# A change to a kernel

A Trainium2 kernel in raw Bass. Each change is traced through the code before it is run; then its result is given, and at the end why.

## The inputs

From the reference program:

~~~python
D_MODEL = 1024
BATCH = 1
SEQ = 256
DEPTH = 2
GRID_W = 64
CTX_LEN = 256
NORM_EPS = 1e-6
ROPE_THETA = 10000.0
Q_BLOCK = 128
GDN_HEADS = 8
GDN_DK = 64
GDN_DV = 64
GDN_CONV = 5
GDN_CHUNK = 64
GDN_QK_W = GDN_HEADS * GDN_DK
GDN_V_W = GDN_HEADS * GDN_DV
MLA_HEADS = 8
MLA_NOPE = 64
MLA_ROPE = 32
MLA_V = 64
MLA_Q_LORA = 256
MLA_KV_LORA = 128
NA_HEADS = 8
NA_DIM = 64
NA_WIN_H = 8
NA_WIN_W = 16
NA_W = NA_HEADS * NA_DIM
GQA_HEADS = 8
GQA_KV_HEADS = 2
GQA_DIM = 64
D_FF = -(-(8 * D_MODEL) // (3 * 256)) * 256
EVEN_SPLITS = (2 * GDN_QK_W + GDN_V_W, GDN_V_W, 2 * GDN_HEADS, 2 * GDN_HEADS, MLA_Q_LORA, MLA_KV_LORA, MLA_ROPE)
ODD_SPLITS = (NA_W, NA_W, NA_W, GQA_HEADS * GQA_DIM, GQA_KV_HEADS * GQA_DIM, GQA_KV_HEADS * GQA_DIM)
IN_EVEN = sum(EVEN_SPLITS)
IN_ODD = sum(ODD_SPLITS)
MIX_EVEN = GDN_V_W + MLA_HEADS * MLA_V
MIX_ODD = NA_W + GQA_HEADS * GQA_DIM
N_EVEN = (DEPTH + 1) // 2
N_ODD = DEPTH // 2
HEAD_DIM = 64
ATTN_WIDTH = D_MODEL // 2
KV_HEADS = 2
def setup_inputs(seed=0):
    out = dict(first_inputs(seed))
    for name, value in second_inputs(seed + 1).items():
        if name != "x":
            out[name + "_2"] = value
    return out
def setup_inputs(seed=0):
    import zlib
    import numpy as np
    out = dict(_drawn_inputs(seed))
    spreads = {}
    factors = {'mla_q_norm': 4.703,
     'mla_kv_norm': 2.98,
     'na_rpb': 12.351,
     'gqa_q_norm': 4.458,
     'gqa_k_norm': 4.477,
     'conv_ln_b_2': 4.665,
     'gdn_out_norm': 2.921}
    for name, (base, spread) in spreads.items():
        noise = np.random.default_rng([zlib.crc32(name.encode()), seed]).standard_normal(out[name].shape)
        drawn = base * np.exp(spread * noise) if base else spread * noise
        out[name] = jnp.asarray(drawn.astype(out[name].dtype))
    for name, factor in factors.items():
        out[name] = (out[name] * factor).astype(out[name].dtype)
    return out
~~~

## The kernel

This version passes the check below. Parts that the changes do not touch are left out, as marked.

~~~python
from contextlib import ExitStack
from dataclasses import dataclass
import concourse.bass as bass
from concourse import mybir
import numpy as np
F32 = mybir.dt.float32
I32 = mybir.dt.int32
ALU = mybir.AluOpType
ACT = mybir.ActivationFunctionType
AX = mybir.AxisListType.X
P = 128
D = 1024
KT = D // P
S = 256
# ... lines 15 to 21 left out
HEADS = 8
# ... lines 23 to 29 left out
def columns(width, start=0):
# ... lines 31 to 38 left out
def pack_tiles(w, tiles, rows=None):
# ... lines 40 to 134 left out
    same = (i // CHUNK) == (j // CHUNK)
# ... lines 136 to 144 left out
        for lv in range(6):
# ... lines 146 to 179 left out
    at, out = 0, {}
# ... lines 181 to 210 left out
        self.sem, self.n = sem, 0
    def reserve(self, k):
        b = self.n
        self.n += k
        return b
# ... lines 216 to 219 left out
class Plan:
    ENGINES = ("sync", "gpsimd", "scalar", "vector", "tensor")
    def __init__(self, nc, ctx, const_at, vector_at, n_blocks):
# ... lines 223 to 230 left out
        self.psum = ctx.enter_context(nc.psum_tensor("banks", [P, 8, 512], F32))
# ... lines 232 to 236 left out
    def sbuf(self, name, n, dt=F32):
        return self.ctx.enter_context(self.nc.sbuf_tensor(name, [P, n], dt))[:, :]
    def counter(self, name):
        if name not in self.counters:
            self.counters[name] = Counter(self.ctx.enter_context(self.nc.semaphore(name)))
        return self.counters[name]
    def c(self, name):
        at, n = self.const_at[name]
        return self.const[:, at:at + n]
    def v(self, name):
        at, n = self.vector_at[name]
        return self.vec[:, at:at + n]
    def bank(self, n, width=512):
        return self.psum[:, n, 0:width]
# ... lines 251 to 275 left out
def matmul_stage(K, n_m, n_k, rhs, T, evac, deps, who=None, k_ready=None, rows=None, banks=(0, 1, 2, 3), squares=False):
# ... lines 277 to 279 left out
    after = []
# ... lines 281 to 323 left out
    K.add(tensor=tensor, scalar=taker("scalar"), vector=sum_squares if squares else taker("vector"))
# ... lines 325 to 330 left out
def token_stage(K, n_k, width, lhs, n_t, evac, deps, banks=(0, 1, 2, 3)):
# ... lines 332 to 346 left out
    K.add(tensor=tensor, scalar=scalar)
# ... lines 348 to 351 left out
    sg = {c: K.counter(c) for c in counts}
    at = {c: sg[c].reserve(x) for c, x in counts.items()}
# ... lines 354 to 381 left out
    K.add(scalar=scalar, tensor=tensor, vector=vector)
# ... lines 383 to 405 left out
    K.add(scalar=scalar, tensor=tensor, vector=vector)
    return applied, ap, [(applied, ap + KT)]
def root_table(K):
    K.add(scalar=lambda act: act.activation(K.spare, K.c("eps"), ACT.Sqrt))
def modulated_norm(K, h, T, lo, gain, shift, out, deps, src_ready=None, beside=None, spread_bank=4):
    shifted = K.counter("shifted")
    b = shifted.reserve(KT)
    halves = range(lo // S, 2) if T == T2 or lo else range(2)
# ... lines 414 to 431 left out
    K.add(scalar=scalar)
    return (lambda k: [(shifted, b + k + 1)]), [(shifted, b + KT)]
def residual(K, h, T, lo, y, gain, deps):
    halves = range(lo // S, 2)
# ... lines 436 to 449 left out
class Modulation:
    def __init__(self, K, layer, n, silu, mod, product_bank, turned_bank, row=None, split=None, first_bank=None):
        self.K, self.layer, self.n, self.silu, self.mod = K, layer, n, silu, mod
        self.banks, self.split, self.first_bank = (product_bank, turned_bank), split or KT, first_bank
        self.sig = [K.counter(x) for x in ("mod_product", "mod_kept", "mod_turned", "mod_added")]
        self.at = [x.reserve(m) for x, m in zip(self.sig, (KT, 2 if split else 1, 1, 1))]
# ... lines 456 to 458 left out
        self.row = K.root[:, self.at[1] % 2, :] if row is None else row
    def reserve(self, lo, hi):
        for k in range(lo, hi):
            self.first.append(self.K.next_blocks(16, (self.sig[0], self.at[0] + k + 1)))
    def after(self, i):
        return [(self.sig[i], self.at[i] + (KT, 1 if self.split == KT else 2, 1, 1)[i])]
    def keep_first(self, act):
        act.wait_ge(self.sig[0].sem, self.at[0] + self.split)
        act.activation(self.row, self.K.bank(self.first_bank), ACT.Copy).then_inc(self.sig[1].sem, 1)
# ... lines 468 to 482 left out
    def keep(self, act):
# ... lines 484 to 486 left out
        act.activation(self.row, self.K.bank(self.banks[0]), ACT.Copy).then_inc(self.sig[1].sem, 1)
# ... lines 488 to 492 left out
    def add(self, dve):
        need(dve, self.after(2))
        bias = self.K.v("b_mod").rearrange("p (l n j m) -> p l n j m", l=2, n=3, j=4)[:, self.layer, self.n]
        two = self.K.bank(self.banks[1]).rearrange("p (m j c x) -> p j m c x", m=4, j=4, c=2)[:, :, :, :, 0]
        out = self.mod[:, self.layer, 16 * self.n:16 * self.n + 16, :].rearrange("p (j m) c -> p j m c", j=4)
        dve.tensor_tensor(out=out, in0=two, in1=bc(bias, 3, 2), op=ALU.add).then_inc(self.sig[3].sem, 1)
def first_norm(K, h, piece, gains, gain, shift, out, tokens_ready, rest_of_constants):
    counts = {"squared": KT, "summed": 1, "rooted": 1, "row_inverses": 1, "n_unit": KT, "n_gains": 1, "n_by_scalar": KT // 2, "n_by_vector": KT // 2}
    sg = {n: K.counter(n) for n in counts}
    at = {n: sg[n].reserve(c) for n, c in counts.items()}
    r = K.inverse[:, 0, :]
    halves = lambda k: [(out[:, k, hf * S:hf * S + S], gain(k, hf), shift(k, hf)) for hf in range(2)]
# ... lines 505 to 517 left out
        act.activation(r, K.bank(5), ACT.Sqrt, bias=K.c("eps"), scale=1.0 / D).then_inc(sg["rooted"].sem, 1)
# ... lines 519 to 541 left out
    K.add(tensor=tensor, scalar=scalar, vector=vector)
# ... lines 543 to 549 left out
    K.add(vector=vector)
# ... lines 551 to 559 left out
def attention_stage(K, rounds, outs, deps, buf, beside=None):
# ... lines 561 to 563 left out
    sg = {x: K.counter(x) for x in names}
    at = {x: sg[x].reserve(c) for x, c in names.items()}
# ... lines 566 to 579 left out
        ins = eng.tensor_copy(o, ps) if by[i] else eng.activation(o, ps, ACT.Copy)
# ... lines 581 to 633 left out
    def scalar(act):
# ... lines 635 to 641 left out
        for r in range(len(rounds) + 1):
# ... lines 643 to 647 left out
            if r and r % 4 == 0:
# ... lines 649 to 652 left out
                act.activation(spread, K.bank(7), ACT.Copy).then_inc(sg["inverses_kept"].sem, 1)
# ... lines 654 to 676 left out
    K.add(tensor=tensor, scalar=scalar, vector=vector)
    return [(sg["group_out"], at["group_out"] + len(outs))]
def rope_stage(K, items, rot, T, deps, tmp):
# ... lines 680 to 682 left out
    def tensor(pe):
        need(pe, deps)
        for i, (x, lo, hi, *_) in enumerate(items):
            if i >= 2:
                pe.wait_ge(done.sem, e + i - 1)
            pe.matmul(K.psum[lo:hi, 4 + i % 2, 0:T], rot[lo:hi, lo:hi], x, start=True, stop=True).then_inc(turned.sem, 1)
# ... lines 689 to 699 left out
    K.add(tensor=tensor, vector=vector)
    return [(done, e + n)]
class TokenProjection:
# ... lines 703 to 705 left out
    def __init__(self, K, x, n_k, token_sums, weight_sums, y, k_ready, groups, ahead=1, half=1, turned=(5, 6, 7, 3), junk=None, sets_free=(), banks=None, behind=None):
        self.K, self.n, self.k_ready, self.groups = K, n_k // 2, k_ready, groups
# ... lines 708 to 711 left out
        self.bank = {i: K.bank(b) for i, b in (banks or self.BANK).items()}
        n = self.n
        counts = {"f_weights": n, "f_tokens": len(groups), "f_products": n + 5, "f_first": 1, "f_quarters": 4}
        self.sg = {c: K.counter(c) for c in counts}
        self.at = {c: self.sg[c].reserve(x) for c, x in counts.items()}
# ... lines 717 to 732 left out
    def add_weights(self, dve, p, name="vector"):
        K, sg = self.K, self.sg
# ... lines 735 to 746 left out
        dve.tensor_tensor(out=t4, in0=b21, in1=t2, op=ALU.subtract).then_inc(sg["f_weights"].sem, 1)
    def add_tokens(self, dve, g, name="vector"):
# ... lines 749 to 756 left out
        dve.tensor_tensor(out=s4, in0=a12, in1=s2, op=ALU.subtract).then_inc(self.sg["f_tokens"].sem, 1)
    def tile(self, k):
        return self.K.bank(self.turned[k // 2])[:, k % 2 * S:k % 2 * S + S]
    def product(self, pe, p, i):
        K, n = self.K, self.n
# ... lines 762 to 775 left out
        return pe.matmul(self.bank[i], left, b, start=(p == 0), stop=(p == n - 1))
# ... lines 777 to 802 left out
                mm = pe.transpose(self.tile(k)[:, half * P:half * P + P], self.y[:, 2 * half + k // 4, k % 4 * P:k % 4 * P + P], self.K.c("ident"))
# ... lines 804 to 809 left out
    def take_first(self, act):
        need(act, [self.final(1)])
        act.activation(self.y[:, 0], self.bank[1], ACT.Copy).then_inc(self.sg["f_first"].sem, 1)
    def roots(self, act):
        sg, y = self.sg, self.y
        sums, partial, root = self.K.token_sum, self.K.token_partial, self.K.token_root[:, 0:2]
# ... lines 816 to 825 left out
    def scale_second(self, act):
        sg, y, inverse = self.sg, self.y, self.K.token_inverse[:, 0:2]
        need(act, [self.hit("row_inverses", 2)])
        act.activation(y[:, 1], y[:, 1], ACT.Copy, scale=inverse[:, 0:1]).then_inc(sg["taken_out_by_scalar"].sem, 1)
    def combine(self, dve):
        sg, y, bank = self.sg, self.y, self.bank
        sums, partial = self.K.token_sum, self.K.token_partial
# ... lines 833 to 850 left out
        sg, y = self.sg, self.y
# ... lines 852 to 877 left out
        K = self.K
        K.add(tensor=tensor, scalar=self.norm, vector=vector)
# ... lines 880 to 884 left out
class ContextKeys:
    def __init__(self, K, u, gk, gv):
        self.K, self.u, self.gk, self.gv = K, u, gk, gv
        self.made = K.counter("products")
        self.at = self.made.reserve(2)
# ... lines 890 to 908 left out
    def take_early(self, act):
        out = self.out
        act.wait_ge(self.made.sem, self.at + 1)
        act.activation(self.gk[:, 0, 0:S], self.K.bank(0, S), ACT.Copy).then_inc(out.sem, 1)
# ... lines 913 to 920 left out
    def late_keys(self):
        K = self.K
        made, out = K.counter("products"), K.counter("taken_out_by_scalar")
        m, o = made.reserve(1), out.reserve(1)
        def scalar(act):
            act.wait_ge(made.sem, m + 1)
            act.activation(self.gk[:, 0, S:], K.bank(7, S), ACT.Copy).then_inc(out.sem, 1)
        K.add(tensor=lambda pe: self.keys(pe, S, K.bank(7)).then_inc(made.sem, 1), scalar=scalar)
        return [(out, o + 1)]
    def late_values(self, banks_free):
        K = self.K
# ... lines 932 to 942 left out
        K.add(tensor=tensor, scalar=scalar)
# ... lines 944 to 946 left out
        self.K, self.piece, self.u = K, piece, R.u.rearrange("p (k n) -> p k n", k=KT)
# ... lines 948 to 951 left out
        banks = {1: 0, 2: 1, 3: 2, 4: 4, 5: 5, 6: 6, 7: 7}
# ... lines 953 to 965 left out
        K, a, b, u, piece = self.K, self.a, self.b, self.u, self.piece
        a.reserve_tail()
        counts = {"squared": KT, "summed": 1, "rooted": 1, "n_unit": KT, "shifted": KT}
        sg = {c: K.counter(c) for c in counts}
        at = {c: sg[c].reserve(x) for c, x in counts.items()}
# ... lines 971 to 1067 left out
        K.add(tensor=tensor, scalar=scalar, vector=vector)
# ... lines 1069 to 1072 left out
        self.K, self.wide, self.u = K, wide, R.u.rearrange("p (k n) -> p k n", k=KT)
# ... lines 1074 to 1090 left out
        K, a, b, u, n = self.K, self.a, self.b, self.u, self.a.n
        a.reserve_tail()
        counts = {"squared": KT, "summed": 1, "rooted": 1, "applied": KT, "shifted": KT}
        sg = {c: K.counter(c) for c in counts}
        at = {c: sg[c].reserve(x) for c, x in counts.items()}
# ... lines 1096 to 1098 left out
        banks = {1: [a.hit("f_first", 1)], 2: [a.hit("f_quarters", 1)], 3: [a.hit("f_quarters", 4)]}
# ... lines 1100 to 1154 left out
        K.add(tensor=tensor, scalar=scalar, vector=vector)
        return (lambda k: [hit("shifted", k + 1)]), *b.done()
class QuarterPairs:
    H = KT // 2
    def __init__(self, K, u, n_pairs, token_sums, sums, quarters, first_out):
        self.K, self.u, self.n, self.n_groups = K, u, n_pairs, n_pairs // 2
        self.t, self.s, self.z, self.p1 = token_sums, sums, quarters, first_out
        counts = {"f_weights": n_pairs, "f_tokens": 4, "f_products": n_pairs, "f_first": self.n_groups, "f_quarters": self.n_groups, "f_gate": self.n_groups, "f_hidden": self.n_groups}
        self.sg = {c: K.counter(c) for c in counts}
        self.at = {c: self.sg[c].reserve(x) for c, x in counts.items()}
# ... lines 1165 to 1177 left out
        before, last = self.hit("f_quarters", self.n_groups - 1), self.hit("f_quarters", self.n_groups)
# ... lines 1179 to 1181 left out
    def add_weights(self, dve, p):
        K = self.K
# ... lines 1184 to 1193 left out
        dve.tensor_tensor(out=s4, in0=a12, in1=s2, op=ALU.subtract).then_inc(self.sg["f_weights"].sem, 1)
# ... lines 1195 to 1198 left out
    def add_tokens(self, dve, k_ready):
# ... lines 1200 to 1202 left out
        dve.tensor_tensor(out=t3, in0=u[:, H:, P:2 * P], in1=u[:, 0:H, P:2 * P], op=ALU.subtract).then_inc(added.sem, 1)
        dve.tensor_tensor(out=t1, in0=u[:, 0:H, P:2 * P], in1=u[:, 0:H, 0:P], op=ALU.subtract).then_inc(added.sem, 1)
        need(dve, [self.hit("f_tokens", 2)])
        dve.tensor_tensor(out=t2, in0=u[:, H:, P:2 * P], in1=t1, op=ALU.subtract).then_inc(added.sem, 1)
        need(dve, [self.hit("f_tokens", 3)])
        dve.tensor_tensor(out=t4, in0=u[:, H:, 0:P], in1=t2, op=ALU.subtract).then_inc(added.sem, 1)
    def product(self, pe, p, i, k_ready=None):
        K, H = self.K, self.H
# ... lines 1211 to 1245 left out
    def take_first(self, act, g):
# ... lines 1247 to 1249 left out
        act.activation(self.p1, self.outs(g)[1], ACT.Copy).then_inc(self.sg["f_first"].sem, 1)
    def combine(self, dve, g):
# ... lines 1252 to 1258 left out
        step(dve.tensor_tensor(out=z[:, 1:4:2], in0=z[:, 4:6], in1=bc(o[5], 1, 2), op=ALU.add))
# ... lines 1260 to 1264 left out
    tiles = lambda g: hidden[:, 2 * g:2 * g + 2, :].rearrange("p f n -> p (f n)").rearrange("p (q n) -> p q n", q=4)
# ... lines 1266 to 1291 left out
    K.add(tensor=lambda pe: made.products(pe, k_ready), scalar=scalar, vector=vector)
# ... lines 1293 to 1297 left out
    tiles = lambda g: hidden[:, 4 * g:4 * g + 4, :].rearrange("p f n -> p (f n)")
# ... lines 1299 to 1320 left out
    K.add(tensor=lambda pe: made.products(pe, k_ready), scalar=scalar, vector=vector)
    return down, made.banks_free()
class WideFeedForward:
    H = KT // 2
    def __init__(self, K, u, n_f, hidden, token_sums, sums, quarters, first_out):
        self.K, self.u, self.n = K, u, n_f
# ... lines 1327 to 1339 left out
    def add_weights(self, dve, p):
# ... lines 1341 to 1348 left out
        dve.tensor_tensor(out=s3, in0=a11, in1=a21, op=ALU.subtract)
        step(dve.tensor_tensor(out=s1, in0=a21, in1=a22, op=ALU.add))
        step(dve.tensor_tensor(out=s2, in0=s1, in1=a11, op=ALU.subtract))
        dve.tensor_tensor(out=s4, in0=a12, in1=s2, op=ALU.subtract).then_inc(sg["f_weights"].sem, 1)
# ... lines 1353 to 1356 left out
    def run(self, k_ready, others_ready, second_half, meanwhile, down):
# ... lines 1358 to 1361 left out
        def tensor(pe):
            def product(p, i):
# ... lines 1364 to 1374 left out
                for k in range(H):
                    if p == 0 and i in (1, 2):
                        need(pe, k_ready(k if i == 1 else H + k))
                    elif p == 0 and i == 3:
# ... lines 1379 to 1400 left out
        def scalar(act):
            for p in range(n):
# ... lines 1403 to 1405 left out
                act.activation(self.p1, self.outs(p)[1], ACT.Copy).then_inc(sg["f_first"].sem, 1)
# ... lines 1407 to 1409 left out
        def vector(dve):
# ... lines 1411 to 1414 left out
            dve.tensor_tensor(out=t3, in0=u[:, H:, S:], in1=u[:, 0:H, S:], op=ALU.subtract).then_inc(sg["f_tokens"].sem, 1)
            dve.tensor_tensor(out=t1, in0=u[:, 0:H, S:], in1=u[:, 0:H, 0:S], op=ALU.subtract).then_inc(sg["f_tokens"].sem, 1)
            dve.wait_ge(sg["f_tokens"].sem, at["f_tokens"] + 2)
            dve.tensor_tensor(out=t2, in0=u[:, H:, S:], in1=t1, op=ALU.subtract).then_inc(sg["f_tokens"].sem, 1)
            dve.wait_ge(sg["f_tokens"].sem, at["f_tokens"] + 3)
            dve.tensor_tensor(out=t4, in0=u[:, H:, 0:S], in1=t2, op=ALU.subtract).then_inc(sg["f_tokens"].sem, 1)
            self.add_weights(dve, 1)
            meanwhile["vector"](dve)
            for p in range(n):
# ... lines 1424 to 1427 left out
                elif p:
                    dve.wait_ge(sg["f_hidden"].sem, at["f_hidden"] + p // 2)
                step(dve.tensor_tensor(out=z[:, 0:5:4], in0=bc(self.p1, 1, 2), in1=o["2,6"], op=ALU.add))
                step(dve.tensor_tensor(out=z[:, 5], in0=z[:, 4], in1=o[7], op=ALU.add))
                step(dve.tensor_tensor(out=z[:, 1:4:2], in0=z[:, 4:6], in1=bc(o[5], 1, 2), op=ALU.add))
# ... lines 1433 to 1457 left out
                return ap.rearrange(f"p ({' '.join(names)}) -> p {' '.join(names)}", **{x: y for x, y in zip(names, shape)})
        raise ValueError(f"no room for {shape}: {[(r[0].shape, r[1]) for r in self.regions]}")
def bc(ap, axis, n):
    ap = ap.unsqueeze(axis)
# ... lines 1462 to 1474 stand in the diff
    order = ((0, 1), (1, 0))
    halves = (slice(0, 64), slice(64, 128))
    level = K.c("levels").rearrange("p (l n) -> p l n", n=64)
    within = K.c("within").rearrange("p (d n) -> p d n", d=2)
    beyond = K.c("beyond").rearrange("p (d n) -> p d n", d=2)
    heads = lambda n: K.bank(n).rearrange("p (h n) -> p h n", n=64)
    nat = lambda m: m.rearrange("p (i q n) -> p q i n", i=4, q=2)
    state = lambda j, u, n: B["states"][u][(2 * j + n) % 3]
    tile = lambda j, u: pairs[j][u][1]
    cols = lambda j, u: slice(tile(j, u) * P, tile(j, u) * P + P)
    def at_head(m, h):
        return m[:, 4 * (h % 2) + h // 2, :]
    def coef(m):
        return bc(m.rearrange("p (q i) -> p q i", q=2), 3, 64)
    def tensor(pe):
        need(pe, deps)
        def grams(j):
            for g in range(2):
                t = tile(j, g) * P
                for p in range(2):
                    for x, right in enumerate((kT, qT)):
                        for i in range(4):
                            for n in range(2):
                                c = slice(t + 64 * n, t + 64 * n + 64)
                                o = K.psum[halves[n], 4 + 2 * g + p, 256 * x + 64 * i:256 * x + 64 * i + 64]
                                mm = pe.matmul(o, kT[halves[p], i, c], right[halves[p], i, c], start=True, stop=True)
                mm.then_inc(gram_made.sem, 1)
        def rows(j):
            for u in range(2):
                pe.wait_ge(sg["g_a"].sem, at["g_a"] + per["g_a"] * j + u + 1)
# ... lines 1505 to 1517 stand in the diff
            for u, (d, t) in enumerate(pairs[j]):
                for h in range(HEADS):
                    p, i = h % 2, h // 2
                    s = 4 * p + i
                    mm = pe.matmul(K.bank(4 + u)[halves[p], i * P:i * P + P], G["egc"][:, d, t, s:s + 1].to_broadcast([P, 64]), K.c("ident"), start=True, stop=True)
                mm.then_inc(sg["g_spread"].sem, 1)
        def levels(j):
            for lv in range(1, 6):
                for u in range(2):
# ... lines 1527 to 1535 stand in the diff
                elif lv == 3 and j == 1:
                    pe.wait_ge(sg["g_qd"].sem, at["g_qd"] + per["g_qd"] * j + 2)
                    grams(2)
                if lv == 4:
                    if j == 1:
                        pe.wait_ge(gram_out.sem, go + 4)
                    fills[j].product(pe, 0, 1)
                elif lv == 5:
                    fills[j].product(pe, 1, 3)
                for u in range(2):
# ... lines 1546 to 1560 stand in the diff
                pe.wait_ge(gram_out.sem, go + 4)
            for u in range(2):
                ke = C[u].rearrange("p h n -> p (h n)")
                pe.wait_ge(sg["g_keys"].sem, at["g_keys"] + per["g_keys"] * j + u + 1)
                pe.wait_ge(sg["g_y"].sem, at["g_y"] + per["g_y"] * j + 10 + u + 1)
# ... lines 1566 to 1577 stand in the diff
            pe.wait_ge(sg["g_uw_out"].sem, at["g_uw_out"] + per["g_uw_out"] * j + 2)
            for n in range(2):
                for u in range(2):
                    if n:
                        pe.wait_ge(sg["g_state"].sem, at["g_state"] + per["g_state"] * j + u + 1)
                    elif j:
                        pe.wait_ge(sg["g_state"].sem,
                                   at["g_state"] + per["g_state"] * (j - 1) + 2 + u + 1)
                    c, st = halves[order[u][n]], state(j, u, n)
                    for h in range(HEADS):
                        p, i = h % 2, h // 2
                        w = W[u][halves[p], i, 64 * order[u][n]:64 * order[u][n] + 64]
                        mm = pe.matmul(K.psum[c, 4 + p, 64 * i:64 * i + 64], w, st[halves[p], i, :], start=True, stop=True)
                    mm.then_inc(sg["g_vp"].sem, 1)
                if n == 0 and j + 1 < NP:
                    rows(j + 1)
                fills[j].product(pe, 4 + 2 * n, 5 + 2 * n)
                for u in range(2):
                    pe.wait_ge(sg["g_new"].sem, at["g_new"] + per["g_new"] * j + 2 * n + u + 1)
                    c = halves[order[u][n]]
                    for h in range(HEADS):
                        p, i = h % 2, h // 2
                        mm = pe.matmul(K.psum[halves[p], 2 * u, 64 * i:64 * i + 64], kd[u][c, 64 * h:64 * h + 64], U[u][c, 64 * h:64 * h + 64], start=True, stop=True)
                    mm.then_inc(sg["g_su"].sem, 1)
                fills[j].product(pe, 5 + 2 * n, 6 + 2 * n)
        def outputs(j):
            o = lambda u, n, p, i: K.psum[halves[p], 4 + 2 * u + n, 64 * i:64 * i + 64]
            for u in range(2):
# ... lines 1606 to 1608 left out
                for n in range(2):
                    for h in range(HEADS):
                        p, i = h % 2, h // 2
                        mm = pe.matmul(o(u, n, p, i), U[u][halves[n], 64 * h:64 * h + 64], at_head(QK[u], h)[halves[n]], start=(i == 0), stop=False, skip_group_check=True)
                mm.then_inc(sg["g_intra"].sem, 1)
            for u in range(2):
                pe.wait_ge(sg["g_intra"].sem, at["g_intra"] + per["g_intra"] * j + u + 1)
                for n in range(2):
                    st = state(j, u, order[u].index(n))
                    for h in range(HEADS):
                        p, i = h % 2, h // 2
                        mm = pe.matmul(o(u, n, p, i), st[halves[p], i, :], QD[u][halves[p], i, 64 * n:64 * n + 64], start=False, stop=True, skip_group_check=True)
                mm.then_inc(sg["g_o"].sem, 1)
        grams(0)
# ... lines 1623 to 1629 stand in the diff
            solve(j)
# ... lines 1631 to 1637 stand in the diff
            for g in range(2):
                act.wait_ge(gram_made.sem, gm + j + g + 1)
                for x in range(2):
                    ins = act.activation(B["gram"][tile(j, g) % 2][x].rearrange("p (q i) n -> p q (i n)", q=2), K.psum[:, 4 + 2 * g:6 + 2 * g, 256 * x:256 * x + 256], ACT.Copy)
                ins.then_inc(gram_out.sem, 1)
        def decays(j):
# ... lines 1644 to 1652 stand in the diff
                    act.wait_ge(sg["g_prod"].sem,
                                at["g_prod"] + per["g_prod"] * j + 2 * (lv - 1) + u + 1)
                    act.activation(PR[u], heads(2 * u), ACT.Copy).then_inc(sg["g_prod_out"].sem, 1)
# ... lines 1656 to 1668 stand in the diff
            for u, (d, t) in enumerate(pairs[j]):
                if j:
                    pool.wait_ge(sg["g_qk"].sem, at["g_qk"] + per["g_qk"] * (j - 1) + u + 1)
                pool.tensor_tensor(out=E[u], in0=bc(within[:, d], 1, 8), in1=bc(G["g"][:, t, 8 * d:8 * d + 8], 2, 64), op=ALU.mult).then_inc(sg["g_a"].sem, 1)
        sources(0)
        for j in range(NP):
            for lv in range(6):
                for u, (d, t) in enumerate(pairs[j]):
                    if lv == 0:
                        pool.wait_ge(sg["g_c"].sem, at["g_c"] + per["g_c"] * j + u + 1)
# ... lines 1679 to 1694 stand in the diff
                            pool.wait_ge(sg["g_su"].sem,
                                         at["g_su"] + per["g_su"] * (j - 1) + 2 + u + 1)
                        pool.tensor_tensor(out=nat(kd[u]), in0=nat(ktok[:, t, :]), in1=coef(G["ekd"][:, d, t, :]), op=ALU.mult)
            for u, (d, t) in enumerate(pairs[j]):
                pool.wait_ge(sg["g_level"].sem, at["g_level"] + per["g_level"] * j + 10 + u + 1)
                ke = C[u].rearrange("p h n -> p (h n)")
                pool.tensor_tensor(out=nat(ke), in0=nat(ktok[:, t, :]), in1=coef(G["egc"][:, d, t, :]), op=ALU.mult).then_inc(sg["g_keys"].sem, 1)
            if j + 1 < NP:
                sources(j + 1)
    def vector(dve):
        step = K.in_turn(dve, "vector")
        need(dve, deps)
        ident = bc(K.c("ident64"), 1, 8)
        def exponents(j, u):
            d, t = pairs[j][u]
            dve.wait_ge(sg["g_rows"].sem, at["g_rows"] + per["g_rows"] * j + u + 1)
            step(dve.tensor_tensor(out=E[u], in0=heads(2 * u + 1), in1=bc(G["gcb"][:, d, t, :], 2, 64), op=ALU.subtract))
            dve.tensor_tensor(out=E[u], in0=E[u], in1=bc(beyond[:, d], 1, 8), op=ALU.add).then_inc(sg["g_e"].sem, 1)
        def coupling(j, u):
# ... lines 1714 to 1736 stand in the diff
                    if lv == 1:
                        dve.wait_ge(sg["g_spread"].sem,
                                    at["g_spread"] + per["g_spread"] * j + u + 1)
                        dve.tensor_tensor(out=QD[u].rearrange("p i n -> p (i n)"), in0=K.bank(4 + u), in1=qT[:, :, cols(j, u)], op=ALU.mult).then_inc(sg["g_qd"].sem, 1)
                    elif lv == 2:
                        dve.tensor_tensor(out=QK[u], in0=B["gram"][tile(j, u) % 2][1], in1=E[u], op=ALU.mult).then_inc(sg["g_qk"].sem, 1)
        def scan(j):
            for n in range(2):
                for u, (d, t) in enumerate(pairs[j]):
                    if n:
                        dve.wait_ge(sg["g_state"].sem, at["g_state"] + per["g_state"] * j + u + 1)
                    elif j:
                        dve.wait_ge(sg["g_state"].sem,
                                    at["g_state"] + per["g_state"] * (j - 1) + 2 + u + 1)
                    step(dve.tensor_tensor(out=state(j, u, n + 1), in0=state(j, u, n), in1=bc(G["gl"][:, order[u][n], 2 * t + d, :], 2, 64), op=ALU.mult))
                for u in range(2):
                    c = halves[order[u][n]]
                    dve.wait_ge(sg["g_vp"].sem, at["g_vp"] + per["g_vp"] * j + 2 * n + u + 1)
                    dve.tensor_tensor(out=nat(U[u][c]), in0=nat(U[u][c]), in1=K.psum[c, 4:6, 0:256].rearrange("p q (i n) -> p q i n", i=4), op=ALU.subtract).then_inc(sg["g_new"].sem, 1)
                if j + 1 < NP:
# ... lines 1757 to 1767 left out
            for u in range(2):
                dve.wait_ge(sg["g_o"].sem, at["g_o"] + per["g_o"] * j + u + 1)
                o = K.psum[:, 4 + 2 * u:6 + 2 * u, 0:256].rearrange("p n (i c) -> p i n c", i=4)
# ... lines 1771 to 1779 left out
        first_level(0)
        for j in range(NP):
            levels(j)
            scan(j)
            if j + 1 < NP:
                first_level(j + 1)
    K.add(tensor=tensor, scalar=scalar, vector=vector, gpsimd=gpsimd)
    return [(sg[n], at[n] + per[n] * NP) for n in ("g_o_out", "g_uw_out")] + fills[-1].after(3)
def even_projections(K, R, u, k_ready, qkvT, gate, qd, kvd, kpe, ktok, vtok, pads, conv, narrow, low_squares):
# ... lines 1789 to 1807 left out
    def tensor(pe):
# ... lines 1809 to 1822 left out
        def key_rows():
            pe.wait_ge(sg["e_narrow"].sem, at["e_narrow"] + 1)
            for t in range(4):
                mm = pe.matmul(K.psum[64:96, 6, t * P:t * P + P], narrow[:, t, :], K.c("ident"), start=True, stop=True)
            mm.then_inc(sg["e_spread"].sem, 1)
        def cumulate():
# ... lines 1829 to 1833 left out
            pe.matmul(sums[:, 64:128], K.c("halves"), flat, start=True, stop=True)
# ... lines 1835 to 1837 left out
        def unit_sum(i):
# ... lines 1839 to 1841 left out
            elif i == 3:
                pe.wait_ge(sg["e_factors"].sem, at["e_factors"] + 1)
                pe.wait_ge(sg["e_diff"].sem, at["e_diff"] + 1)
            elif i >= 4:
                pe.wait_ge(sg["e_root"].sem, at["e_root"] + i - 3)
            pe.matmul(sum_bank(i), K.c("halves"), K.square[:, i % 2], start=True, stop=True).then_inc(sg["e_sum"].sem, 1)
        def turn(i):
# ... lines 1849 to 1852 left out
            elif i == 4:
# ... lines 1854 to 1858 left out
            for m in range(4):
                t = i % 4
                mm = pe.transpose(turn_bank(i)[:, m * P:m * P + P], src[:, m, t * P:t * P + P], K.c("ident"))
# ... lines 1862 to 1867 left out
        for f in range(NF - 1):
# ... lines 1869 to 1871 left out
            elif f == 2:
# ... lines 1873 to 1884 left out
    def scalar(act):
        def take(f):
            act.wait_ge(sg["e_product"].sem, at["e_product"] + f + 1)
            ps = K.bank(f % 4)
            if f < 12:
                if f >= 2:
                    act.wait_ge(sg["e_conv"].sem, at["e_conv"] + f - 1)
                ins = act.activation(pads[f % 2][:, :, 2:2 + S], ps.rearrange("p (s n) -> p s n", s=2), ACT.Copy)
            elif f < 15:
                ins = act.activation(qd[:, f - 12, :] if f < 14 else kvd[:, 0, :], ps, ACT.Copy)
# ... lines 1895 to 1902 left out
        def turn_out(i):
            act.wait_ge(sg["e_turned"].sem, at["e_turned"] + i + 1)
            act.activation((vtok if i < 4 else ktok)[:, i % 4, :], turn_bank(i), ACT.Copy).then_inc(sg["e_turn_out"].sem, 1)
        act.wait_ge(sg["e_cleared"].sem, at["e_cleared"] + 1)
        act.wait_ge(sg["e_gates"].sem, at["e_gates"] + 1)
        act.activation(narrow, ab[:, :, 64:96], ACT.Copy).then_inc(sg["e_narrow"].sem, 1)
# ... lines 1909 to 1917 left out
        for f in range(NF - 1):
# ... lines 1919 to 1929 left out
            if f == 2:
                act.wait_ge(sg["e_spread"].sem, at["e_spread"] + 1)
                act.activation(kpe[64:96, :], K.psum[64:96, 6, :], ACT.Copy).then_inc(sg["e_key"].sem, 1)
            elif f == 4:
# ... lines 1934 to 1958 left out
    def vector(dve):
# ... lines 1960 to 1991 left out
        dve.tensor_tensor(out=x[:, :, 0:16], in0=ab[:, :, 0:16], in1=bc(R.rows[:, 16:32], 1, 4), op=ALU.add).then_inc(sg["e_shifted"].sem, 1)
# ... lines 1993 to 1996 left out
        dve.scalar_tensor_tensor(out=g, in0=soft[:, :, 0:16], scalar=-1.0, in1=bc(ea, 1, 4), op0=ALU.mult, op1=ALU.mult).then_inc(sg["e_decay"].sem, 1)
# ... lines 1998 to 2002 left out
        dve.tensor_tensor(out=diff, in0=diff, in1=strength, op=ALU.subtract).then_inc(sg["e_diff"].sem, 1)
# ... lines 2004 to 2032 left out
def output_norm(K, O, gate, deps):
# ... lines 2034 to 2038 left out
    def tensor(pe):
        for i in range(4):
            pe.wait_ge(squared.sem, sq + i + 1)
            pe.matmul(K.bank(4 + i), K.c("halves"), squares[i], start=True, stop=True).then_inc(summed.sem, 1)
# ... lines 2043 to 2060 left out
def even_mixer(K, R, u, k_ready, mod_pieces):
    T = T2
# ... lines 2063 to 2070 left out
    B = {"ktok": ya.get(4, 512), "vtok": ya.get(4, 512)}
# ... lines 2072 to 2119 left out
def latent_up(K, qd, kvd, kpe, q, k, values, tmp, deps, banks_free, normalise):
# ... lines 2121 to 2129 left out
    def tensor(pe):
# ... lines 2131 to 2138 left out
        for h in range(HEADS):
# ... lines 2140 to 2145 left out
            if h == 2:
                need(pe, banks_free)
                pe.matmul(K.psum[64:96, 4, 0:S], K.c("rot_mla")[64:96, 64:96], kpe[64:96, lat], start=True, stop=True).then_inc(sg["l_key_turned"].sem, 1)
# ... lines 2149 to 2160 left out
    def scalar(act):
        for h in range(HEADS):
            act.wait_ge(sg["l_products"].sem, at["l_products"] + h + 1)
            act.activation(q[0:96, h, :], K.psum[0:96, h % 4, :], ACT.Copy, scale=96 ** -0.5).then_inc(sg["l_taken"].sem, 1)
        for m in range(4):
            act.wait_ge(sg["l_products"].sem, at["l_products"] + HEADS + m + 1)
            act.activation(k[0:64, 2 * m, :], K.bank(m)[0:64], ACT.Copy)
            act.activation(k[0:64, 2 * m + 1, :], K.bank(m)[64:128], ACT.Copy).then_inc(sg["l_taken"].sem, 1)
        act.wait_ge(sg["l_products"].sem, at["l_products"] + 13)
        for t in range(4):
            act.activation(values[:, t], K.bank(t), ACT.Copy).then_inc(sg["l_taken"].sem, 1)
# ... lines 2172 to 2191 left out
    def gpsimd(pool):
        pool.wait_ge(sg["l_key"].sem, at["l_key"] + 1)
        pool.dma_start(k[64:96], bc(kpe[64:96, :], 1, HEADS)).then_inc(spread.sem, 16)
# ... lines 2195 to 2207 left out
def head_norms(K, gq, gk, scaled_gain, tmp, squares_made):
# ... lines 2209 to 2214 left out
    def sums(pe):
# ... lines 2216 to 2218 left out
        pe.matmul(K.bank(6), K.c("halves"), K.inverse[:, 1], start=True, stop=True).then_inc(sg["h_sums"].sem, 1)
# ... lines 2220 to 2291 left out
def bias_window(K, R, deps):
    done = K.counter("bias_ready")
    db = done.reserve(1)
    def vector(dve):
# ... lines 2296 to 2299 left out
        dve.tensor_tensor(out=flat, in0=flat, in1=bc(K.c("outside"), 1, 64), op=ALU.add).then_inc(done.sem, 1)
# ... lines 2301 to 2326 left out
def sparse_mixer(K, R, layer, u, deps, k_ready, ahead):
    area = Area(R.arena, R.y)
    q, kk, values, mask = area.get(4, S), area.get(1, S), area.get(2, P), area.get(2, S)
# ... lines 2330 to 2469 left out
    def scalar(act):
# ... lines 2471 to 2495 left out
        for m in range(len(tiles)):
# ... lines 2497 to 2518 left out
            elif m == 19:
                act.wait_ge(sg["in_meaned"].sem, at["in_meaned"] + 1)
                act.activation(z.rearrange("p m n -> p (m n)"), K.bank(5), ACT.Copy).then_inc(sg["in_pool"].sem, 1)
# ... lines 2522 to 2527 left out
    def vector(dve):
# ... lines 2529 to 2567 left out
        def normalise():
            dve.wait_ge(sg["in_root"].sem, at["in_root"] + 1)
            step(dve.reciprocal(K.inverse[:, 0, 0:S], K.root[:, 0, 0:S]))
            dve.tensor_tensor(out=xc, in0=xc, in1=bc(K.inverse[:, 0, 0:S], 1, 2), op=ALU.mult).then_inc(sg["in_normed"].sem, 1)
# ... lines 2572 to 2866 left out
~~~

## The check

Each version is built for the chip and then run in the instruction-level simulator with its race detector on. The run must end, and the outputs must be finite and agree with the reference within bounds. A version can fail by a data race, a semaphore race, a deadlock, NaN or inf, wrong values, a read of memory that it has not written, or a refusal by the build. The simulator fills memory that was never written with NaN and refuses most reads of bytes that still belong to an earlier tile. The race detector takes semaphore waits and drains, with what follows from them, as order. Queue order serves between TensorE's matmuls and transposes, except in the row-tile case below; on another engine it does not order a compute instruction's write after an earlier compute instruction's read, whatever the distance. It also counts as data races, when nothing orders them, two engines on one PSUM bank and 32-partition quadrant, reads included; two matmuls from different row tiles of one tiling mode into one bank and quadrant; and two Pool instructions in which different Q7 cores both read or both write the same 16 partitions, the cores being counted from each operand's start partition. A wait on an engine's compute instruction covers its earlier compute instructions. Most reads of SBUF or PSUM bytes last written under another tensor's name are refused, padding included.

## Change 1, to the kernel above

~~~diff
--- before.py
+++ after.py
@@ -1462,13 +1462,15 @@
     return ap.to_broadcast([n if i == axis else s for i, s in enumerate(ap.shape)])
 def delta_stage(K, B, G, pairs, fills, last_gate, deps):
     per = {"g_a": 2, "g_rows": 2, "g_e": 2, "g_exp": 2, "g_c": 2, "g_spread": 2, "g_qd": 2, "g_qk": 2,
-           "g_level": 12, "g_lv0": 2, "g_prod": 10, "g_prod_out": 10, "g_px": 8, "g_py": 10, "g_x": 10, "g_y": 12, "g_keys": 2,
+           "g_level": 12, "g_prod": 10, "g_prod_out": 10, "g_py": 10, "g_across": 10, "g_x": 10, "g_y": 12, "g_keys": 2,
            "g_uw": 2, "g_uw_out": 2, "g_vp": 4, "g_new": 4, "g_su": 4, "g_state": 4, "g_intra": 2, "g_o": 2, "g_o_out": 2}
     NP = len(pairs)
     sg = {n: K.counter(n) for n in per}
     at = {n: sg[n].reserve(c * NP) for n, c in per.items()}
     gram_made, gram_out = K.counter("g_gram"), K.counter("g_gram_out")
     gm, go = gram_made.reserve(4), gram_out.reserve(4)
+    moved = [K.counter(f"g_moved_{u}") for u in range(2)]
+    mv = [c.reserve(64 * NP) for c in moved]
     E, C, L, X, Y, PR = (B[n] for n in ("E", "C", "L", "X", "Y", "PR"))
     kd, QK, QD, U, W = (B[n] for n in ("kd", "QK", "QD", "U", "W"))
     qT, kT, ktok, vtok, O = B["qT"], B["kT"], B["ktok"], B["vtok"], B["O"]
@@ -1505,13 +1507,13 @@
                 for n in range(2):
                     mm = pe.matmul(heads(2 * u + 1)[halves[n]], K.c("ones")[halves[n], 0:64], E[u][halves[n]], start=True, stop=True)
                 mm.then_inc(sg["g_rows"].sem, 1)
-        def first_level(j):
+        def across(j, lv):
             for u in range(2):
-                pe.wait_ge(sg["g_level"].sem, at["g_level"] + per["g_level"] * j + u + 1)
-                for m in range(8):
-                    for n in range(2):
-                        mm = pe.matmul(heads(2 * u + 1)[halves[n], m, :], L[u][0][halves[n], m, :], K.c("ident")[halves[n], halves[n]], start=True, stop=True)
-                mm.then_inc(sg["g_lv0"].sem, 1)
+                pe.wait_ge(sg["g_y"].sem, at["g_y"] + per["g_y"] * j + 2 * lv + u + 1)
+                y = Y[u].rearrange("p h n -> p (h n)")
+                for i in range(4):
+                    mm = pe.transpose(K.bank(2 * u + 1)[:, i * P:i * P + P], y[:, i * P:i * P + P], K.c("ident"))
+                mm.then_inc(sg["g_across"].sem, 1)
         def spread(j):
             if j:
                 pe.wait_ge(sg["g_o_out"].sem, at["g_o_out"] + per["g_o_out"] * (j - 1) + 2)
@@ -1527,9 +1529,10 @@
                     pe.wait_ge(sg["g_level"].sem,
                                at["g_level"] + per["g_level"] * j + 2 * lv + u + 1)
                     pe.wait_ge(sg["g_x"].sem, at["g_x"] + per["g_x"] * j + 2 * (lv - 1) + u + 1)
-                    for m in range(8):
+                    for h in range(HEADS):
+                        p, i = h % 2, h // 2
                         for n in range(2):
-                            mm = pe.matmul(heads(2 * u)[halves[n], m, :], L[u][lv % 2][halves[n], m, :], X[u][halves[n], m, :], start=True, stop=True)
+                            mm = pe.matmul(heads(2 * u)[halves[n], h, :], L[u][lv % 2][halves[p], 4 * n + i, :], X[u][halves[p], 2 * i + n, :], start=True, stop=True)
                     mm.then_inc(sg["g_prod"].sem, 1)
                 if lv == 1:
                     spread(j)
@@ -1546,15 +1549,12 @@
                     pe.wait_ge(sg["g_prod_out"].sem,
                                at["g_prod_out"] + per["g_prod_out"] * j + 2 * (lv - 1) + u + 1)
                     pe.wait_ge(sg["g_y"].sem, at["g_y"] + per["g_y"] * j + 2 * (lv - 1) + u + 1)
-                    if lv < 5:
-                        for m in range(8):
-                            for n in range(2):
-                                mm = pe.matmul(heads(2 * u)[halves[n], m, :], Y[u][halves[n], m, :], PR[u][halves[n], m, :], start=True, stop=True)
-                        mm.then_inc(sg["g_px"].sem, 1)
                     for m in range(8):
                         for n in range(2):
                             mm = pe.matmul(heads(2 * u + 1)[halves[n], m, :], PR[u][halves[n], m, :], Y[u][halves[n], m, :], start=True, stop=True)
                     mm.then_inc(sg["g_py"].sem, 1)
+                if lv < 5:
+                    across(j, lv)
         def solve(j):
             pe.wait_ge(sg["g_qd"].sem, at["g_qd"] + per["g_qd"] * j + 2)
             if j == 1:
@@ -1566,12 +1566,12 @@
                 def turned(n):
                     for h in range(HEADS):
                         p, i = h % 2, h // 2
-                        mm = pe.matmul(K.psum[halves[p], (1, 4)[u] + n, 64 * i:64 * i + 64], ke[halves[n], 64 * h:64 * h + 64], at_head(Y[u], h)[halves[n]], start=True, stop=True)
+                        mm = pe.matmul(K.psum[halves[p], (1, 4)[u] + n, 64 * i:64 * i + 64], ke[halves[n], 64 * h:64 * h + 64], Y[u][:, h, :][halves[n]], start=True, stop=True)
                     return mm
                 turned(0)
                 for h in range(HEADS):
                     for n in range(2):
-                        pe.matmul(K.bank(3 * u)[halves[n], 64 * h:64 * h + 64], at_head(Y[u], h)[halves[n]], vtok[halves[n], tile(j, u), 64 * h:64 * h + 64], start=True, stop=True)
+                        pe.matmul(K.bank(3 * u)[halves[n], 64 * h:64 * h + 64], Y[u][:, h, :][halves[n]], vtok[halves[n], tile(j, u), 64 * h:64 * h + 64], start=True, stop=True)
                 turned(1).then_inc(sg["g_uw"].sem, 1)
             fills[j].product(pe, 3, 4)
         def scan(j):
@@ -1623,7 +1623,7 @@
         need(pe, last_gate["others_taken"])
         rows(0)
         last_gate["product"](pe)
-        first_level(0)
+        across(0, 0)
         need(pe, last_gate["taken"])
         for j in range(NP):
             levels(j)
@@ -1631,7 +1631,7 @@
             scan(j)
             outputs(j)
             if j + 1 < NP:
-                first_level(j + 1)
+                across(j + 1, 0)
     def scalar(act):
         need(act, deps)
         def grams(j):
@@ -1644,9 +1644,21 @@
             for u in range(2):
                 act.wait_ge(sg["g_e"].sem, at["g_e"] + per["g_e"] * j + u + 1)
                 act.activation(E[u], E[u], ACT.Exp).then_inc(sg["g_exp"].sem, 1)
+        def move(j):
+            for u in range(2):
+                act.wait_ge(sg["g_c"].sem, at["g_c"] + per["g_c"] * j + u + 1)
+                for p in range(2):
+                    for n in range(2):
+                        act.dma_start(C[u][halves[p], 4 * n:4 * n + 4, :], L[u][1][halves[n], 4 * p:4 * p + 4, :]).then_inc(moved[u].sem, 16)
+        def take_across(j, lv):
+            for u in range(2):
+                act.wait_ge(sg["g_across"].sem, at["g_across"] + per["g_across"] * j + 2 * lv + u + 1)
+                act.activation(X[u], heads(2 * u + 1), ACT.Copy).then_inc(sg["g_x"].sem, 1)
         grams(0)
         decays(0)
+        move(0)
         last_gate["take"](act)
+        take_across(0, 0)
         for j in range(NP):
             for lv in range(1, 6):
                 for u in range(2):
@@ -1656,13 +1668,18 @@
                 if lv == 3 and j == 1:
                     act.wait_ge(sg["g_qk"].sem, at["g_qk"] + per["g_qk"] * j + 2)
                     grams(2)
+                if lv < 5:
+                    take_across(j, lv)
             for u in range(2):
                 act.wait_ge(sg["g_uw"].sem, at["g_uw"] + per["g_uw"] * j + u + 1)
                 act.activation(U[u], K.bank(3 * u), ACT.Copy)
                 act.activation(W[u].rearrange("p i (n c) -> p n i c", n=2), K.psum[:, (1, 4)[u]:(3, 6)[u], 0:256].rearrange("p n (i c) -> p n i c", i=4), ACT.Copy).then_inc(sg["g_uw_out"].sem, 1)
             if j + 1 < NP:
                 decays(j + 1)
+                move(j + 1)
             fills[j].keep(act)
+            if j + 1 < NP:
+                take_across(j + 1, 0)
     def gpsimd(pool):
         need(pool, deps)
         def sources(j):
@@ -1679,16 +1696,20 @@
                         if j:
                             pool.wait_ge(sg["g_prod"].sem,
                                          at["g_prod"] + per["g_prod"] * (j - 1) + 6 + u + 1)
-                    elif lv == 1 and j:
-                        pool.wait_ge(sg["g_prod"].sem,
-                                     at["g_prod"] + per["g_prod"] * (j - 1) + 8 + u + 1)
+                    elif lv == 1:
+                        pool.wait_ge(moved[u].sem, mv[u] + 64 * (j + 1))
+                        pool.wait_ge(sg["g_level"].sem, at["g_level"] + per["g_level"] * j + u + 1)
                     elif lv == 2:
-                        pool.wait_ge(sg["g_lv0"].sem, at["g_lv0"] + per["g_lv0"] * j + u + 1)
                         pool.wait_ge(sg["g_y"].sem, at["g_y"] + per["g_y"] * j + u + 1)
                     elif lv > 2:
                         pool.wait_ge(sg["g_prod"].sem,
                                      at["g_prod"] + per["g_prod"] * j + 2 * (lv - 3) + u + 1)
-                    pool.tensor_tensor(out=L[u][lv % 2], in0=C[u], in1=bc(level[:, 6 * d + lv, :], 1, 8), op=ALU.mult).then_inc(sg["g_level"].sem, 1)
+                    mask = level[:, 6 * d + lv, :]
+                    if lv:
+                        ins = pool.tensor_tensor(out=L[u][lv % 2], in0=C[u], in1=bc(mask, 1, 8), op=ALU.mult)
+                    else:
+                        ins = pool.tensor_tensor(out=L[u][0].rearrange("p (i q) n -> p q i n", q=2), in0=L[u][1].rearrange("p (q i) n -> p q i n", q=2), in1=bc(bc(mask, 1, 4), 1, 2), op=ALU.mult)
+                    ins.then_inc(sg["g_level"].sem, 1)
                 if lv == 1:
                     for u, (d, t) in enumerate(pairs[j]):
                         if j:
@@ -1714,23 +1735,16 @@
             if j % 2 == 0:
                 dve.wait_ge(gram_out.sem, go + j + u + 1)
             if j:
-                dve.wait_ge(sg["g_uw"].sem, at["g_uw"] + per["g_uw"] * (j - 1) + u + 1)
+                dve.wait_ge(sg["g_prod"].sem, at["g_prod"] + per["g_prod"] * (j - 1) + 8 + u + 1)
             dve.wait_ge(sg["g_exp"].sem, at["g_exp"] + per["g_exp"] * j + u + 1)
-            dve.tensor_tensor(out=C[u], in0=B["gram"][tile(j, u) % 2][0], in1=E[u], op=ALU.mult).then_inc(sg["g_c"].sem, 1)
+            dve.tensor_tensor(out=L[u][1], in0=B["gram"][tile(j, u) % 2][0], in1=E[u], op=ALU.mult).then_inc(sg["g_c"].sem, 1)
         def first_level(j):
             for u in range(2):
                 dve.wait_ge(sg["g_level"].sem, at["g_level"] + per["g_level"] * j + u + 1)
                 dve.tensor_tensor(out=Y[u], in0=ident, in1=L[u][0], op=ALU.subtract).then_inc(sg["g_y"].sem, 1)
-            for u in range(2):
-                dve.wait_ge(sg["g_lv0"].sem, at["g_lv0"] + per["g_lv0"] * j + u + 1)
-                dve.tensor_tensor(out=X[u], in0=ident, in1=heads(2 * u + 1), op=ALU.subtract).then_inc(sg["g_x"].sem, 1)
         def levels(j):
             for lv in range(1, 6):
                 for u in range(2):
-                    if lv < 5:
-                        dve.wait_ge(sg["g_px"].sem,
-                                    at["g_px"] + per["g_px"] * j + 2 * (lv - 1) + u + 1)
-                        dve.tensor_tensor(out=X[u], in0=X[u], in1=heads(2 * u), op=ALU.subtract).then_inc(sg["g_x"].sem, 1)
                     dve.wait_ge(sg["g_py"].sem, at["g_py"] + per["g_py"] * j + 2 * (lv - 1) + u + 1)
                     dve.tensor_tensor(out=Y[u], in0=Y[u], in1=heads(2 * u + 1), op=ALU.subtract).then_inc(sg["g_y"].sem, 1)
                 for u in range(2):
~~~

### Trace

1. The hunks, in order.
- Counters: `g_lv0` and `g_px` go, `g_across` (10 per pair) comes; `moved[u]` reserves 64 per pair.
- TensorE `first_level` becomes `across`: four transposes of `Y[u]` into bank `2u+1`.
- The level product into bank `2u` now takes `L[u]` and `X[u]` at `halves[p]` and writes `halves[n], h`.
- The `g_px` matmuls into bank `2u` go; `across(j, lv)` follows each `lv < 5`.
- `solve` reads `Y[u][:, h, :]` instead of `at_head`.
- The two calls become `across(0, 0)` and `across(j + 1, 0)`.
- ScalarE gains `move` (four DMAs `L[u][1]` to `C[u]`) and `take_across` (bank `2u+1` to `X[u]`, increments `g_x`), with their calls.
- Pool: new waits at `lv == 1`; level 0 reads `L[u][1]` and writes `L[u][0]` permuted.
- VectorE: `coupling` writes `L[u][1]` behind `g_prod`; its `X` updates go.

2. Counts per pair. `g_across`: `across(j, 0)` and `lv` 1 to 4, two each, 10. `g_x`: five `take_across` calls, two each, 10. `moved[u]`: 4 DMAs × 16 = 64, and Pool waits for `64 * (j + 1)` above `mv[u]`. Can DMAs of pair j+1 fill pair j's count? `move(j + 1)` follows the `g_uw` waits of pair j, after Pool passed level 1. Only full counts are awaited. All agree with the reservations.

3. Operand legality. Each transpose reads `y[:, i*128:i*128+128]` from SBUF and writes 128 columns, 512 in all, one bank. The DMAs are plain SBUF to SBUF copies, 64 partitions × 4 × 64, issued from ScalarE. The destinations are the four blocks (p, n) of `C[u]`, disjoint. The Pool level-0 operands all start at partition 0. Dtypes of `L` and `C` are declared in lines left out.

4. The new level product, run for `lv = 1, u = 0`. The line:
`pe.matmul(heads(2 * u)[halves[n], h, :], L[u][lv % 2][halves[p], 4 * n + i, :], X[u][halves[p], 2 * i + n, :], ...)`.
The Trainium skill, "TensorE: Matmul & The Clock Gate", states that the row of a tile is where the operands start in SBUF and the column is where the output starts in PSUM.
- h=0, n=0: rows 0, bank 0, partitions 0–63, columns 0–63.
- h=0, n=1: rows 0, bank 0, partitions 64–127, columns 0–63.
- h=1, n=0: rows 64, bank 0, partitions 0–63, columns 64–127.
- h=1, n=1: rows 64, bank 0, partitions 64–127, columns 64–127.
- h=4 (p=0, i=2): rows 0 again, columns 256–319.
- h=7, n=1: rows 64, partitions 64–127, columns 448–511.

All sixteen are 64×64 tiles, one tiling mode.

5. Do two row tiles write one bank and quadrant unordered? Matmuls (h=0, n=0) and (h=1, n=0) both write quadrants 0 and 1 of bank 0, from row tiles 0 and 64. The loop body holds no wait and no drain; the only increment is `mm.then_inc(sg["g_prod"].sem, 1)` after all sixteen. The old line used `halves[n]` for operands and output alike, so row tile 0 wrote partitions 0–63 only and row tile 64 wrote 64–127 only. Elsewhere the kernel keeps crossing tiles apart: `grams` puts row tile p in bank `4 + 2 * g + p`, and `outputs` places `pe.wait_ge(sg["g_intra"]...)` between its two row assignments. The Trainium skill, "PSUM — Partial Sum Buffer", states that different row tiles cannot access one bank at once, that software must synchronise them, and that disjoint columns do not avoid it. The check counts this pair as a data race and withholds queue order across row tiles. Nothing orders the pair, on any schedule.

6. Is that loop reached, pair 0? `rows(0)` gives `g_rows`, VectorE `exponents` gives `g_e`, `decays(0)` gives `g_exp`, `coupling` gives `g_c` 1 and 2. `move(0)` and Pool level 0 both wait on `g_c` and only read `L[u][1]`. Pool gives `g_level` 1, 2; VectorE `first_level(0)` gives `g_y` 1, 2; `across(0, 0)` waits `g_y >= u + 1`; `take_across(0, 0)` gives `g_x` 1, 2. Pool level 1 waits `moved` 64 and `g_level >= u + 1`, then gives `g_level` 3, 4. TensorE waits `g_level >= 3` and `g_x >= 1`. `last_gate["take"]` precedes `take_across` and `last_gate["product"]` precedes `across`, so no cycle shows. The bodies of `last_gate` and the first `coupling` call are left out.

7. An earlier race on the way? Pool level 1 overwrites `L[u][1]`, read by the DMAs and by level 0; the two new waits cover both readers. It reads `C[u]`, which the four DMAs fill completely before `moved` reaches 64. `across(0, 0)` overwrites bank `2u+1`, last read by `exponents`, ordered through `g_e`, `g_exp`, `g_c`, `g_level`, `g_y`. `X[u]` is first written whole by `take_across(0, 0)`, before the `g_x` wait. These accesses are in order.

8. Bank `2u+1` in later levels. `across(j, lv)` waits `g_y >= 12j + 2lv + u + 1`, for `lv = 1, u = 0` the value 3, which is VectorE's subtraction reading that bank. The `g_py` matmuls of level `lv + 1` overwrite the bank after TensorE waited `g_x >= 10j + 2lv + u + 1`, ScalarE's copy. That copy overwrites `X[u]` behind `g_across`, which covers the earlier product. ScalarE and VectorE never meet on the bank.

9. Removed waits. VectorE lost the `g_px` wait and its read of bank `2u`; the product of level `lv + 1` is still behind the `PR` copy, since TensorE waited `g_prod_out` at level `lv`. `coupling` lost the `g_uw` wait because it no longer writes `C[u]`; `move(j + 1)` does, after ScalarE's `g_uw` waits, which cover `turned`'s reads of `ke`. `coupling` overwrites `L[u][1]` behind `g_prod >= 10(j-1) + 8 + u + 1`, the level-5 product. Level 2 lost `g_lv0`; TensorE no longer reads `L[u][0]` of level 0, and `g_y` covers VectorE's read.

10. Layout. After the transpose, `X[u]` holds at partition `64p + c`, slot `2i + n`, head `2i + p` of chunk n, matching `X[u][halves[p], 2 * i + n, :]`. `C[u][halves[p], 4n + i]` matches `L[u][..][halves[p], 4 * n + i]`. `Y` is in natural head order through the level-0 permutation, matching `solve`. Whether the unturned blocks of `C` suit the stationary side with these masks depends on constants left out; any such error would surface only at the final comparison.

11. Weighing. Counts, waits and first writes close. The fault of step 5 is certain on every schedule and comes at pair 0, level 1, `u = 0`, well before values are compared. A refusal by the build is not indicated by the printed lines. The forecast is a data race: matmuls from row tiles 0 and 64 into the same quadrants of bank 0.

Verdict before the run: it fails with a data race (chance of passing: 4 in 100).

### Result

The version failed with a data race.

~~~text
PsumBankConflict: PSUM bank conflict (core 0): PE WRITE(banks) and the earlier PE WRITE(banks) both use PSUM bank 0, partitions 0-31, and nothing orders them: the earlier instruction is PE instruction #357 and engine PE is only synchronized with PE instructions through #352. PSUM collision: two Tensor Engine matmuls from different row tiles (stationary operands at SBUF partitions 0 and 64, tiling mode 64x64) write the same PSUM bank quadrant (partitions 0-63 and 0-63) without ordering. The PE array runs different row tiles of one tiling mode concurrently; on trn2 this is NRT error 1004 (PSUM_COLLISION) at 4 or more fp32 columns per matmul and silently wrong sums at 1-2 columns.
Prior Instruction I-7588 :  PE Matmult wait:S[g_x]>=1 out=[dt.float32@banks_set:[[4096, 64], [1, 64]]] in=[dt.float32@normed_set:[[4096, 64], [1, 64]], dt.float32@mix_set+2560:[[4096, 64], [1, 64]]] start_tensor_calc=True stop_tensor_calc=True tile_size=(64, 64) tile_position=(0, 0) 
Current Instruction I-7590 :  PE Matmult out=[dt.float32@banks_set+64:[[4096, 64], [1, 64]]] in=[dt.float32@normed_set+262144:[[4096, 64], [1, 64]], dt.float32@mix_set+264704:[[4096, 64], [1, 64]]] start_tensor_calc=True stop_tensor_calc=True tile_size=(64, 64) tile_position=(64, 0) 
~~~

## Trying a fix

Step 5 found it: the message's #357 and I-7590 are its h=0 and h=1 products, stationary partitions 0 and 64, tiling mode 64x64, both on bank 0 partitions 0-63. The repair sends row tile p to bank `2 * u + p`; bank `2 * u + 1` is free after the `g_x` wait.

~~~diff
--- before.py
+++ after.py
@@ -1533,5 +1533,5 @@
                         p, i = h % 2, h // 2
                         for n in range(2):
-                            mm = pe.matmul(heads(2 * u)[halves[n], h, :], L[u][lv % 2][halves[p], 4 * n + i, :], X[u][halves[p], 2 * i + n, :], start=True, stop=True)
+                            mm = pe.matmul(K.psum[halves[n], 2 * u + p, 64 * i:64 * i + 64], L[u][lv % 2][halves[p], 4 * n + i, :], X[u][halves[p], 2 * i + n, :], start=True, stop=True)
                     mm.then_inc(sg["g_prod"].sem, 1)
                 if lv == 1:
@@ -1665,5 +1665,5 @@
                     act.wait_ge(sg["g_prod"].sem,
                                 at["g_prod"] + per["g_prod"] * j + 2 * (lv - 1) + u + 1)
-                    act.activation(PR[u], heads(2 * u), ACT.Copy).then_inc(sg["g_prod_out"].sem, 1)
+                    act.activation(PR[u].rearrange("p (i q) n -> p q i n", q=2), K.psum[:, 2 * u:2 * u + 2, 0:256].rearrange("p q (i n) -> p q i n", i=4), ACT.Copy).then_inc(sg["g_prod_out"].sem, 1)
                 if lv == 3 and j == 1:
                     act.wait_ge(sg["g_qk"].sem, at["g_qk"] + per["g_qk"] * j + 2)
~~~

Each bank now gets one row tile per level product. The `PR` copy waits `g_prod`, reads both banks back into head order, and `g_prod_out` precedes the `g_py` overwrite of bank `2 * u + 1`. No count or space changes. The risk is a second fault hidden so far: the moved blocks, the masks, or a race in a left-out line. The printed chains and the layout close, so passing is likelier than not. Chance of passing: 83 in 100.

The patched version passed the check.

The pass confirms that the product and the `PR[u]` copy agree, in order and in values; the patched version was not run on a chip. The patch cures the fault: each row tile has its own bank, and no wait is added. It keeps the whole change and gives up only the idleness of bank `2 * u + 1` during the product. The printed lines show no second place to mend.

## Why change 1 failed

The rule that decides the case is in the message and in the Trainium skill, "PSUM — Partial Sum Buffer": different row tiles may not write one bank and quadrant together, and software must order them. Before the change, `halves[n]` stood for operands and output alike, which kept the two row tiles in separate quadrants.

A run of the failing version on a chip would be at risk as well: that page reports error 1004 at four or more fp32 columns per matmul, and these write 64 (not run).

The trace in hindsight. The forecast of the trace was right. Step 5 decided it, on the tile table of step 4. Steps 3 and 6 rested on left-out lines (dtypes, `last_gate`, the first `coupling` call); the run built and reached the loop, which settles both. Step 8's "never meet" was argued for the later levels. Step 10 left open whether the unturned blocks of `C` suit the masks; the patched version keeps `move` and the masks unchanged, so the values agree in the simulator.

To carry over. When a change gives a tiled matmul's operands a different partition index from its output (`halves[p]` against `halves[n]`), list row tile, bank and quadrant for each trip. Two row tiles of one tiling mode that write one bank and quadrant, even at disjoint columns, need separate banks or quadrants, or an order between them such as a wait on the earlier matmul's increment.
